# A change to a kernel

A Trainium2 kernel in raw Bass. Each change is traced through the code before it is run; then its result is given, and at the end why.

## The inputs

From the reference program:

~~~python
D_MODEL = 1024
BATCH = 1
SEQ = 256
DEPTH = 1
D_MIX = D_MODEL
ATTN_HEAD_DIM = 64
ATTN_HEADS = (D_MIX // 2) // ATTN_HEAD_DIM
ATTN_KV_HEADS = 2
ATTN_WIDTH = ATTN_HEADS * ATTN_HEAD_DIM
ATTN_KV_WIDTH = ATTN_KV_HEADS * ATTN_HEAD_DIM
WINDOW = 128
BLOCK = 128
ROPE_THETA = 10000.0
GLA_HEADS = 4
GLA_WIDTH = D_MIX - ATTN_WIDTH
GLA_DV = GLA_WIDTH // GLA_HEADS
GLA_DK = GLA_DV // 2
GLA_QK_WIDTH = GLA_HEADS * GLA_DK
GLA_GATE_RANK = 16
GLA_GATE_TAU = 16.0
GLA_CHUNK = 64
D_FF = 2816
PLE_DIM = 256
EPS = 1e-6
IN_SIZES = (ATTN_WIDTH, ATTN_KV_WIDTH, ATTN_KV_WIDTH,
            GLA_QK_WIDTH, GLA_QK_WIDTH, GLA_WIDTH, GLA_GATE_RANK, GLA_WIDTH)
D_IN = sum(IN_SIZES)
DEPTH_2 = 2
N_AB_LAYERS = (DEPTH_2 + 1) // 2
N_C_LAYERS = DEPTH_2 // 2
M_HEADS = 4
M_QK_DIM = 64
M_V_DIM = 128
M_CHUNK = 64
GATE_SOFTCAP = 15.0
G_HEADS = 4
G_K_DIM = 128
G_V_DIM = 128
G_CHUNK = 64
SHORT_CONV = 4
C_HEADS = 8
C_K_DIM = D_MODEL // C_HEADS
C_V_DIM = D_MODEL // C_HEADS
C_CHUNK = 32
def setup_inputs(seed=0):
    out = dict(first_inputs(seed))
    for name, value in second_inputs(seed + 1).items():
        if name != "x":
            out[name + "_2"] = value
    return out
def setup_inputs(seed=0):
    import zlib
    import numpy as np
    out = dict(_drawn_inputs(seed))
    spreads = {}
    factors = {'q_norm': 6.104,
     'k_norm': 5.215,
     'attn_sinks': 31.34,
     'ple_gate_norm': 3.801,
     'ffn_conv_b_2': 2.739}
    for name, (base, spread) in spreads.items():
        noise = np.random.default_rng([zlib.crc32(name.encode()), seed]).standard_normal(out[name].shape)
        drawn = base * np.exp(spread * noise) if base else spread * noise
        out[name] = __import__('jax').numpy.asarray(drawn.astype(out[name].dtype))
    for name, factor in factors.items():
        out[name] = (out[name] * factor).astype(out[name].dtype)
    return out
~~~

## The kernel

This version passes the check below. Parts that the changes do not touch are left out, as marked.

~~~python
from contextlib import ExitStack
import numpy as np
import concourse.bass as bass
from concourse import mybir
F32 = mybir.dt.float32
F32R = mybir.dt.float32r
U32 = mybir.dt.uint32
ALU = mybir.AluOpType
ACT = mybir.ActivationFunctionType
AX_X = mybir.AxisListType.X
P = 128
SEQ = 256
NT = SEQ // P
# ... lines 14 to 25 left out
PARTS = [("ffn0", 3 * GROUPS), ("mix0", 10), ("mix0o", 4), ("ffn1", 3 * GROUPS), ("emb", 1), ("ple", 4),
# ... lines 27 to 67 left out
def build(nc, A, out, numbered, stop=None):
    const_at, _ = shape_constants()
    ctx = ExitStack()
    with ctx:
        steps = Steps(nc, ctx, numbered)
        after = steps.after
# ... lines 74 to 89 left out
        arena = sb("arena", [P, 13824])
# ... lines 91 to 135 left out
        GAINS = [("ffn0", [A["ffn1_norm"][0]], "first_gain"), ("mix0", [A["mix_norm"][0]], "mix0.n11"),
                 ("ffn1", [A["ffn2_norm"][0]], "ffn1.n11"), ("emb", [A["ple_norm"][0]], "emb.e1"),
# ... lines 138 to 216 left out
        def ffn_loop(eng, body):
            body(0)
            with eng.Fori(1, GROUPS // 2 - 1) as i:
                body(i)
        def piece_of(p, shape):
            a, b = shape[0] // 2, shape[1]
            r = raw[:, (p // 2) % RING, (p % 2) * a * b:(p % 2 + 1) * a * b]
            return r, whi[:, p % RING, 0:a * b], wlo[:, p % RING, 0:a * b]
        def split_hi(act, p, shape=(4, 512), i=0):
            if p == 0:
                act.wait_ge(first_half_in, 32)
            elif p % 2 == 0 or p == 1:
                act.wait_ge(loaded[(p // 2) % RING], 32 * (p // 2 // RING + 1) + 32 * i)
            if not (isinstance(i, int) and p + 2 * RING * i < RING):
                act.wait_ge(used, p - RING + 1 + 2 * RING * i)
            r, hi, _ = piece_of(p, shape)
            nc.scalar.activation(hi, r, ACT.Copy).then_inc(hi_done, 1)
        def split_lo(dve, p, shape=(4, 512), i=0):
            dve.wait_ge(hi_done, p + 1 + 2 * RING * i)
            r, hi, lo = piece_of(p, shape)
            nc.vector.tensor_tensor(lo, r, hi.bitcast(F32), ALU.subtract).then_inc(lo_done, 1)
        def gate_piece(p):
            r, _, _ = piece_of(p, (8, 16))
            both = whi[:, p % RING, 0:128].rearrange("p (k h n) -> p k h n", k=4, h=2)
            return r.rearrange("p (k n) -> p k n", k=4), both[:, :, 0, :], both[:, :, 1, :]
        def split_gate_hi(act, p, m):
            if m == 0:
                act.wait_ge(loaded[(p // 2) % RING], 32 * (p // 2 // RING + 1))
            act.wait_ge(used, p - RING + 1)
            r, hi, _ = gate_piece(p)
            nc.scalar.activation(hi, r, ACT.Copy).then_inc(hi_done, 1)
        def split_gate_lo(dve, p, m):
            dve.wait_ge(hi_done, p + 1)
            r, hi, lo = gate_piece(p)
            nc.vector.tensor_tensor(lo, r, hi.bitcast(F32), ALU.subtract).then_inc(lo_done, 1)
        def weights(p, a, b):
            return (whi[:, p % RING, 0:a * b].rearrange("p (a b) -> p a b", a=a),
                    wlo[:, p % RING, 0:a * b].rearrange("p (a b) -> p a b", a=a))
        def three(pe_out, sh, sl, mh, ml, start, stop):
            nc.tensor.matmul(pe_out, sh, mh, start=start, stop=False, skip_group_check=True)
            nc.tensor.matmul(pe_out, sh, ml, start=False, stop=False, skip_group_check=True)
            return nc.tensor.matmul(pe_out, sl, mh, start=False, stop=stop, skip_group_check=True)
        def pe_turn(pe, X, t, b, to, tile, ready):
            pe.wait_ge(*after(ready))
            for c in range(4):
                last = nc.tensor.transpose(bank(to, c * P, P), tile[:, t, b * BANK + c * P:b * BANK + c * P + P], ident)
            last.then_inc(*steps.did("pe", f"{X}.T{t}{b}"))
        def turned(t, b, at):
            return (bank(at).rearrange("p (c t) -> p c t", c=4),
                    xh[:, 4 * b:4 * b + 4, t * P:t * P + P], xl[:, 4 * b:4 * b + 4, t * P:t * P + P])
        def act_turn(act, X, t, b, at):
            src, hi, _ = turned(t, b, at)
            act.wait_ge(*after(f"{X}.T{t}{b}"))
            nc.scalar.activation(hi, src, ACT.Copy).then_inc(*steps.did("act", f"{X}.xh{t}{b}"))
        def dve_turn(dve, X, t, b, at):
            src, hi, lo = turned(t, b, at)
            dve.wait_ge(*after(f"{X}.xh{t}{b}"))
            nc.vector.tensor_tensor(lo, src, hi.bitcast(F32), ALU.subtract).then_inc(*steps.did("dve", f"{X}.xl{t}{b}"))
        half_power = few.take(64)
        first_gain_rows = arena[0:KC, 8192:8192 + P]
        first_gain = few.take(KC)
        opening_dump = arena[:, 6144:8192].rearrange("p (t d) -> p t d", t=NT)
        def act_rstds(act, name, r, total, count):
            nc.scalar.activation(r, total, ACT.Ln, scale=1.0 / count, bias=eps_col).then_inc(*steps.did("act", f"{name}.log"))
            act.wait_ge(*after(f"{name}.log"))
            nc.scalar.activation(r, r, ACT.Exp, scale=-0.5).then_inc(*steps.did("act", name))
        def pool_rstd(pool, name, total, n, count, scratch):
            nc.gpsimd.tensor_scalar(scratch, total, 1.0 / count, EPS, ALU.mult, ALU.add)\
                .then_inc(*steps.did("pool", f"{name}.mean"))
            pool.wait_ge(*after(f"{name}.mean"))
            nc.gpsimd.tensor_tensor(scratch, scratch, half_power[:, 0:n], ALU.pow)\
                .then_inc(*steps.did("pool", name))
        ADD = {"ffn0": 0.5, "mix0o": 1.0, "ffn1": 0.5}
        POST = {"abo": "abp", "ffn2": "ffn2p", "hgo": "hgp", "ffn3": "ffn3p"}
        TILE_FIRST = ("mix0", "ple", "ab")
        ROWS_FIRST = ("ffn1", "ffn2", "hg", "ffn3")
        BANKS = [(t, b) for t in range(NT) for b in range(2)]
        sums = {}
        eps_col = few.take(1)
        def log_exp_table():
# ... lines 297 to 303 stand in the diff
            return sums[X]
        def cut(tile, t, b):
            return tile[:, t, b * BANK:b * BANK + BANK]
        def product_ready(prev, t, b):
            if (t, b) == (1, 1):
                return used, 2 * (first_slot[prev] + dict(PARTS)[prev])
            return after(f"{prev}.acc{t}{b}")
        def act_squares(act, src, total, t, b, done, dump=None):
            nc.scalar.activation(cut(nrm, t, b) if dump is None else dump, src, ACT.Square, scale=float(D) ** -0.5, accum_out=total[:, 2 * t + b:2 * t + b + 1])\
                .then_inc(*steps.did("act", done))
        def act_between(act, prev, X):
            post = prev in POST
            def product_squares(t, b):
                act.wait_ge(*product_ready(prev, t, b))
                dump = cut(nrm, t, b)
                if X and (t, b) == (1, 0):
                    act.wait_ge(*after(f"{prev}.p10"))
                    dump = bank(2)
                act_squares(act, bank(2 * t + b), row_sums(prev)[0], t, b, f"{prev}.ps{t}{b}", dump)
                if b == 0:
                    act_first_half(act, prev, "ps", t)
            def gate(t, b):
                act.wait_ge(*product_ready(prev, t, b))
                nc.scalar.activation(cut(sgm, t, b), bank(2 * t + b), ACT.Sigmoid).then_inc(*steps.did("act", f"ple.g{t}{b}"))
            def squares(t, b):
                wait_h(act, prev, t, b)
                act_squares(act, cut(h, t, b), row_sums(X)[0], t, b, f"{X}.ss{t}{b}")
                if b == 0 and prev != "ple":
                    act_first_half(act, X, "ss", t)
            def turn(t, b):
                act_turn(act, X, t, b, turn_bank(X, t, b))
            if prev != "ple":
                log_exp_table()
            if prev == "x":
                act_opening(act)
                return
            if post:
                product_squares(0, 0)
                product_squares(0, 1)
                act_rstd(act, prev, "ps", 0)
                if X:
                    first_pieces(split_hi, act, X, (2,))
                    squares(0, 0)
                    squares(0, 1)
                    act_rstd(act, X, "ss", 0)
                product_squares(1, 0)
                product_squares(1, 1)
                if X:
                    turn(0, 0)
                act_rstd(act, prev, "ps", 1)
                if X:
                    turn(0, 1)
                    first_pieces(split_hi, act, X, (3,))
                    squares(1, 0)
                    squares(1, 1)
                    act_rstd(act, X, "ss", 1)
            elif X in TILE_FIRST:
                if prev == "ple":
                    gate(0, 0)
                    gate(0, 1)
                squares(0, 0)
                squares(0, 1)
                if prev != "ple":
                    act_rstd(act, X, "ss", 0)
                if prev == "ple":
                    gate(1, 0)
                first_pieces(split_hi, act, X, (2,))
                if X == "ple":
                    squares(1, 0)
                turn(0, 0)
                if X == "mix0":
                    squares(1, 0)
                turn(0, 1)
                if prev == "ple":
                    gate(1, 1)
                    first_pieces(split_hi, act, X, (3,))
                if X == "ple":
                    squares(1, 1)
                    act_rstd(act, X, "ss", 1)
                    first_pieces(split_hi, act, X, (3,))
                    more_pieces(split_hi, act, X)
                    turn(1, 0)
                    turn(1, 1)
                    return
                if prev == "ple":
                    squares(1, 0)
                else:
                    first_pieces(split_hi, act, X, (3,))
                squares(1, 1)
# ... lines 393 to 398 stand in the diff
                act_rstd(act, X, "ss", 0)
                squares(1, 0)
                turn(0, 0)
                turn(0, 1)
                squares(1, 1)
                act_rstd(act, X, "ss", 1)
            if X:
                if X in ROWS_FIRST and not post:
                    first_pieces(split_hi, act, X, (2, 3))
                turn(1, 0)
                turn(1, 1)
        def wait_h(eng, prev, t, b):
            eng.wait_ge(*after(f"{prev}.h{t}{b}"))
        def act_opening(act):
            X = "ffn0"
            def high(t, b):
                act.wait_ge(*after(f"{X}.n{t}{b}"))
                _, hi, _ = turned(t, b, 0)
                nc.scalar.activation(hi, first_columns(t, b), ACT.Copy).then_inc(*steps.did("act", f"{X}.xh{t}{b}"))
            def squares(t, b):
                if b == 0:
                    act.wait_ge(x_in[t], 16)
                act_squares(act, cut(h, t, b), row_sums(X)[0], t, b, f"{X}.ss{t}{b}", cut(opening_dump, t, b))
            high(0, 0)
            first_pieces(split_hi, act, X, (0, 1))
            high(0, 1)
            squares(0, 0)
            first_pieces(split_hi, act, X, (2,))
            squares(0, 1)
            high(1, 0)
            high(1, 1)
            first_pieces(split_hi, act, X, (3,))
            squares(1, 0)
            squares(1, 1)
            for t in range(NT):
                act_first_half(act, X, "ss", t)
                act_rstd(act, X, "ss", t)
        def first_columns(t, b):
            return cut(nrm, t, b).rearrange("p (c t) -> p c t", c=4)
        def dve_opening(dve):
            X = "ffn0"
            def scaled(t, b):
                dve.wait_ge(*after(f"{X}.T{t}{b}"))
                nc.vector.tensor_tensor(first_columns(t, b), bank(turn_bank(X, t, b)).rearrange("p (c t) -> p c t", c=4),
                                        first_gain[:, 4 * b:4 * b + 4].unsqueeze(2).broadcast_to([P, 4, P]), ALU.mult)\
                    .then_inc(*steps.did("dve", f"{X}.n{t}{b}"))
            def low(t, b):
                dve.wait_ge(*after(f"{X}.xh{t}{b}"))
                _, hi, lo = turned(t, b, 0)
                nc.vector.tensor_tensor(lo, first_columns(t, b), hi.bitcast(F32), ALU.subtract)\
                    .then_inc(*steps.did("dve", f"{X}.xl{t}{b}"))
            dve.wait_ge(*after("first_gain.T"))
            nc.vector.tensor_copy(first_gain, bank(6, 0, KC)).then_inc(*steps.did("dve", "first_gain"))
            dve.wait_ge(*after("first_gain"))
            scaled(0, 0)
            scaled(0, 1)
            low(0, 0)
            first_pieces(split_lo, dve, X, (0, 1))
            low(0, 1)
            scaled(1, 0)
            scaled(1, 1)
            low(1, 0)
            first_pieces(split_lo, dve, X, (2,))
            low(1, 1)
            first_pieces(split_lo, dve, X, (3,))
        def pe_opening(pe, piece):
            X = "ffn0"
            pe.wait_ge(*after("zero_r"))
            pe.wait_ge(*after("hid_zero"))
            pe_idle_products(pe, 6, 4)
            pe.wait_ge(first_gain_in, 16)
            pe.wait_ge(ident_in, 16)
            nc.tensor.transpose(bank(6, 0, KC), first_gain_rows, ident[0:KC, 0:KC]).then_inc(*steps.did("pe", "first_gain.T"))
            def turn(t, b):
                for c in range(4):
                    last = nc.tensor.transpose(bank(turn_bank(X, t, b), c * P, P), h[:, t, b * BANK + c * P:b * BANK + c * P + P], ident)
                last.then_inc(*steps.did("pe", f"{X}.T{t}{b}"))
            pe.wait_ge(x_in[0], 16)
            turn(0, 0)
            turn(0, 1)
# ... lines 479 to 482 left out
            turn(1, 0)
            turn(1, 1)
# ... lines 485 to 494 left out
        def act_first_half(act, part, ss, t):
            total, r = row_sums(part)
            act.wait_ge(*after(f"{part}.{ss}{t}0"))
            nc.scalar.activation(r[:, t:t + 1], total[:, 2 * t:2 * t + 1], ACT.Identity, bias=eps_col)\
                .then_inc(*steps.did("act", f"{part}.{ss}m{t}"))
        def act_rstd(act, part, ss, t):
            total, r = row_sums(part)
            m = r[:, t:t + 1]
            act.wait_ge(*after(f"{part}.{ss}{t}1"))
            act.wait_ge(*after(f"{part}.{ss}m{t}"))
            nc.scalar.activation(m, total[:, 2 * t + 1:2 * t + 2], ACT.Ln, bias=m).then_inc(*steps.did("act", f"{part}.{ss}n{t}"))
            act.wait_ge(*after(f"{part}.{ss}n{t}"))
            nc.scalar.activation(m, m, ACT.Exp, scale=-0.5).then_inc(*steps.did("act", f"{part}.{ss}r{t}"))
        def pool_between(pool, prev, X):
            if prev != "ple":
                return
            total, r = row_sums(X)
            for t in range(NT):
                m = r[:, t:t + 1]
                pool.wait_ge(*after(f"{X}.ss{t}0"))
                nc.gpsimd.tensor_scalar(m, total[:, 2 * t:2 * t + 1], EPS, None, ALU.add).then_inc(*steps.did("pool", f"{X}.ssm{t}"))
                pool.wait_ge(*after(f"{X}.ss{t}1"))
# ... lines 517 to 520 left out
        def dve_between(dve, prev, X):
            post = prev in POST
            def product_gain(t, b):
# ... lines 524 to 528 left out
                nc.vector.tensor_tensor(cut(nrm, t, b), bank(2 * t + b), g[:, b * BANK:b * BANK + BANK], ALU.mult)\
                    .then_inc(*steps.did("dve", f"{prev}.p{t}{b}"))
            def gated(t, b):
                dve.wait_ge(*after(f"ple.g{t}{b}"))
                nc.vector.tensor_tensor(cut(sgm, t, b), cut(sgm, t, b), cut(emb, t, b), ALU.mult).then_inc(*steps.did("dve", f"ple.m{t}{b}"))
            def add(t, b):
                hh = cut(h, t, b)
                if prev in ADD:
                    dve.wait_ge(*product_ready(prev, t, b))
                    last = nc.vector.scalar_tensor_tensor(hh, bank(2 * t + b), ADD[prev], hh, ALU.mult, ALU.add)
                elif post:
                    dve.wait_ge(*after(f"{prev}.psr{t}"))
                    dve.wait_ge(*after(f"{prev}.p{t}{b}"))
                    last = nc.vector.scalar_tensor_tensor(hh, cut(nrm, t, b), row_sums(prev)[1][:, t:t + 1], hh, ALU.mult, ALU.add)
                else:
                    if (t, b) != (1, 0):
                        gated(t, b)
                    dve.wait_ge(*after(f"ple.m{t}{b}"))
                    last = nc.vector.tensor_tensor(hh, hh, cut(sgm, t, b), ALU.add)
                last.then_inc(*steps.did("dve", f"{prev}.h{t}{b}"))
            def normed(t, b):
                g = gain_of(dve, X)[:, b * BANK:b * BANK + BANK]
                if X in SCALED_LATE:
                    dve.wait_ge(*after(f"{prev}.h{t}{b}"))
                    nc.vector.tensor_tensor(cut(nrm, t, b), cut(h, t, b), g, ALU.mult).then_inc(*steps.did("dve", f"{X}.n{t}{b}"))
                    return
                dve.wait_ge(*after(f"{X}.ssr{t}"))
                nc.vector.scalar_tensor_tensor(cut(nrm, t, b), cut(h, t, b), row_sums(X)[1][:, t:t + 1],
                                               g, ALU.mult, ALU.mult)\
                    .then_inc(*steps.did("dve", f"{X}.n{t}{b}"))
            def turn(t, b):
                dve_turn(dve, X, t, b, turn_bank(X, t, b))
            if prev == "x":
                dve_opening(dve)
                return
            if post:
                product_gain(0, 0)
                product_gain(0, 1)
                add(0, 0)
                add(0, 1)
                if X:
                    first_pieces(split_lo, dve, X, (2,))
                product_gain(1, 0)
                if X:
                    normed(0, 0)
                    normed(0, 1)
                product_gain(1, 1)
                if X:
                    turn(0, 0)
                add(1, 0)
                add(1, 1)
                if X:
                    turn(0, 1)
                    first_pieces(split_lo, dve, X, (3,))
                    normed(1, 0)
                    normed(1, 1)
                    turn(1, 0)
                    turn(1, 1)
                return
            elif X in TILE_FIRST:
                add(0, 0)
                add(0, 1)
                normed(0, 0)
                normed(0, 1)
                if prev == "ple":
                    gated(1, 0)
                    turn(0, 0)
                    first_pieces(split_lo, dve, X, (2,))
                    turn(0, 1)
                    add(1, 0)
                    add(1, 1)
                else:
                    add(1, 0)
                    if X == "mix0":
                        turn(0, 0)
                        first_pieces(split_lo, dve, X, (2,))
                    else:
                        first_pieces(split_lo, dve, X, (2,))
                        turn(0, 0)
                    add(1, 1)
                    turn(0, 1)
                if X != "mix0":
                    first_pieces(split_lo, dve, X, (3,))
                normed(1, 0)
                normed(1, 1)
                if X == "mix0":
                    first_pieces(split_lo, dve, X, (3,))
# ... lines 616 to 621 stand in the diff
                add(0, 1)
                normed(0, 0)
                normed(0, 1)
                add(1, 0)
                turn(0, 0)
                add(1, 1)
            if X in ROWS_FIRST:
                turn(0, 1)
                normed(1, 0)
                normed(1, 1)
                first_pieces(split_lo, dve, X, (2,))
                turn(1, 0)
                turn(1, 1)
                first_pieces(split_lo, dve, X, (3,))
            elif X:
                normed(1, 0)
                normed(1, 1)
                turn(1, 0)
                turn(0, 1)
                turn(1, 1)
        EARLY_TURN = {"ffn0": 2, "mix0o": 2, "ffn1": 2, "ple": 3}
        def pe_turn_first(pe, X):
            for b in range(2):
                pe_turn(pe, X, 0, b, turn_bank(X, 0, b), nrm, f"{X}.n0{b}")
        def pe_turn_second(pe, X):
            for b in range(2):
                pe_turn(pe, X, 1, b, turn_bank(X, 1, b), nrm, f"{X}.n1{b}")
        IDLE_TURN = {"ffn1": 0, "ffn2": 4, "hg": 4, "ffn3": 4}
        IDLE_TURNED = {}
        IDLE_BANK = {"hg": (6, 2)}
        def pe_idle_products(pe, n, to):
            for _ in range(n):
                nc.tensor.matmul(bank(to), zero_r[:, :], hidh[:, 0, :, :], start=True, stop=True, skip_group_check=True)
        def pe_between(pe, X, piece=None):
            prev = dict((st, p) for p, st in steps_of)[X]
            if prev == "x":
                pe_opening(pe, piece)
                return
            if prev not in EARLY_TURN:
                pe_turn_first(pe, X)
            if X == "ple":
                pe_turn_second(pe, X)
                pe.wait_ge(*after("ple.xl01"))
                for k in range(4):
                    piece(0, k)
                wait_turned(pe, X, 1)
                for k in range(4):
                    piece(1, k)
                return
            if piece and X not in ROWS_FIRST:
                pe.wait_ge(*after(f"{X}.xl00"))
                piece(0, 0)
                piece(0, 1)
                pe.wait_ge(*after(f"{X}.xl01"))
                piece(0, 2)
            if X in ROWS_FIRST:
                pe_idle_products(pe, IDLE_TURN[X], 6 if X == "hg" else 4)
                pe.wait_ge(*after(f"{X}.xl00"))
                piece(0, 0)
                piece(0, 1)
                if prev in POST:
                    pe.wait_ge(*after(f"{X}.xl01"))
                    piece(0, 2)
                    pe_turn_second(pe, X)
                    piece(0, 3)
                    wait_turned(pe, X, 0)
                    piece(1, 0)
                    piece(1, 1)
                    wait_turned(pe, X, 1)
                    piece(1, 2)
                    piece(1, 3)
                    return
                pe_turn_second(pe, X)
                pe.wait_ge(*after(f"{X}.xl01"))
                piece(0, 2)
                wait_turned(pe, X, 0)
                piece(1, 0)
                piece(1, 1)
                piece(0, 3)
                wait_turned(pe, X, 1)
# ... lines 702 to 734 left out
        def pe_last_pieces(pe, X, p, parts, split=(), ready={}, turned=False):
# ... lines 736 to 745 left out
            for at, (t, b, n) in enumerate(order):
# ... lines 747 to 762 left out
                elif n == len(parts) - 1:
# ... lines 764 to 770 left out
        def pe_unit(pe, p, rows=(), columns=(), shape=(4, 512), which=(0, 1, 2, 3), tile=None, done=None):
            for k in which:
# ... lines 773 to 787 left out
                elif not done and tile != 0:
# ... lines 789 to 798 left out
        def pe_rows_piece(pe, n, t, k):
# ... lines 800 to 810 left out
            elif k == 3 and n >= 2:
# ... lines 812 to 893 left out
        def act_hidden(act, n, g, q, p, i, last_piece=None):
# ... lines 895 to 900 left out
            if n < 2 and f"ffn{n}" in SCALED_LATE:
                if first:
                    act.wait_ge(*after(f"ffn{n}.ssr1"))
                r = row_sums(f"ffn{n}")[1]
# ... lines 905 to 923 left out
        def dve_hidden(dve, n, g, q, i):
            G0 = n * GROUPS
            if n < 2:
                dve.wait_ge(sg_ready, g + G0 + 1)
                if f"ffn{n}" in SCALED_LATE:
                    r = row_sums(f"ffn{n}")[1]
# ... lines 930 to 965 left out
        def act_ffn(act, n, following):
# ... lines 967 to 996 left out
            first_pieces(split_hi, act, following, (0, 1))
            if n == 1:
                act_turn_p(act)
        def dve_ffn(dve, n, following):
# ... lines 1001 to 1032 left out
            first_pieces(split_lo, dve, following, (0, 1))
# ... lines 1034 to 1037 left out
        def more_pieces(split, eng, st):
            if st in ("ple", "ab"):
                first_pieces(split, eng, st, (4, 5))
        def first_pieces(split, eng, st, which):
            for k in which if st in stages else ():
                if st in ("ple", "ab"):
                    if st == "ple":
                        split(eng, 2 * first_slot["emb"] + k, (2, D))
                    elif k < 4:
                        split(eng, 2 * first_slot["ab"] + k, (4, 512))
                    else:
                        (split_gate_hi if split is split_hi else split_gate_lo)(eng, 2 * first_slot["ab"] + k, k - 4)
                else:
                    split(eng, 2 * first_slot[st] + k)
# ... lines 1052 to 1170 left out
        def dve_a_sums(dve, name):
# ... lines 1172 to 1174 left out
            nc.vector.tensor_reduce(s_rows[:, :, at], v.rearrange("p t (k d) -> p t k d", d=64), AX_X, ALU.add)\
                .then_inc(*steps.did("dve", f"a.ss{name}"))
# ... lines 1177 to 1385 left out
        def dve_level_l(dve, X, n, half, q, k, e, l, ready=()):
# ... lines 1387 to 1560 left out
        def act_mix0(act):
# ... lines 1562 to 1596 left out
            first_pieces(split_hi, act, "ffn1", (0, 1))
        def dve_mix0(dve):
# ... lines 1599 to 1640 left out
            first_pieces(split_lo, dve, "ffn1", (0, 1))
# ... lines 1642 to 1669 left out
        def act_ple(act):
            total = emb_sums[0]
            act.wait_ge(used, 2 * first_slot["ple"])
            for t in range(NT):
                nc.scalar.activation(rows(sgm[:, t, :]), made(t), ACT.Square, accum_out=total[:, t:t + 1])\
                    .then_inc(*steps.did("act", f"emb.ss{t}"))
            out_splits(split_hi, act, "ple", range(4, 8))
            act.wait_ge(*after("emb.ss1"))
            first_pieces(split_hi, act, "ab", (0, 1))
        emb_sums = few.take(NT), few.take(NT)
        def pool_ple(pool):
            total, r = emb_sums
            for t in range(NT):
                pool.wait_ge(*after(f"emb.ss{t}"))
                pool_rstd(pool, f"emb.r{t}", total[:, t:t + 1], 1, D, r[:, t:t + 1])
        def dve_ple(dve):
# ... lines 1686 to 1692 left out
            first_pieces(split_lo, dve, "ab", (0, 1))
# ... lines 1694 to 1927 left out
        def dve_m_sums(dve):
            dve.wait_ge(*after("m.sq"))
            nc.vector.tensor_reduce(m_ss, m_sq.rearrange("p (k d) -> p k d", d=P), AX_X, ALU.add).then_inc(*steps.did("dve", "m.ss"))
# ... lines 1931 to 1946 left out
        def dve_row_sums(dve, name, sq, ss):
            dve.wait_ge(*after(f"{name}.sq"))
            nc.vector.tensor_reduce(ss, sq.rearrange("p (k d) -> p k d", d=P), AX_X, ALU.add).then_inc(*steps.did("dve", f"{name}.ss"))
# ... lines 1950 to 1955 left out
        def pool_delta(pool):
            pool_delta_masks(pool)
            for name, ss, count, r in (("m", m_ss, P, m_r), ("dk", k_ss, 1, k_r), ("dq", q_ss, 1, q_r)):
                pool.wait_ge(*after(f"{name}.ss"))
                pool_rstd(pool, f"{name}.rr", ss, 8, count, r)
# ... lines 1961 to 2044 left out
        def pe_delta_level(pe, n, part):
            top, low = halves
            for t in range(NT):
                b = solved_bank(n, t, part)
                if part == 0:
# ... lines 2050 to 2057 left out
                    for x in range(4):
# ... lines 2059 to 2062 left out
                        elif n < LAST:
# ... lines 2064 to 2239 left out
        def act_ab(act):
# ... lines 2241 to 2268 left out
            act.wait_ge(*after("m.ss"))
# ... lines 2270 to 2272 left out
            act.wait_ge(*after("dk.ss"))
# ... lines 2274 to 2307 left out
            first_pieces(split_hi, act, "ffn2", (0, 1))
        def dve_ab(dve):
# ... lines 2310 to 2356 left out
            def between(n):
                if n < 2:
                    S("dg", (n + 2,))
                elif n < 4:
                    out_splits(split_lo, dve, "abo", (n - 2,))
                elif n == 4:
# ... lines 2363 to 2371 left out
            first_pieces(split_lo, dve, "ffn2", (0, 1))
# ... lines 2373 to 2447 left out
        def act_h_gate(act, u):
            act.wait_ge(used, hu(HG[u]) + 4)
            act.wait_ge(*after("h0.l7"))
            if u == 1:
                act.wait_ge(*after("ho0.ss"))
# ... lines 2453 to 2537 left out
        def act_h_rstd(act, u):
            act.wait_ge(*after(f"ho{u}.ss"))
# ... lines 2540 to 2542 left out
        def dve_h_sums(dve, u):
            dve.wait_ge(*after(f"ho{u}.sq"))
            nc.vector.tensor_reduce(h_ss[u], h_sq[u].rearrange("p (k d) -> p k d", d=P), AX_X, ALU.add).then_inc(*steps.did("dve", f"ho{u}.ss"))
# ... lines 2546 to 2588 left out
        def act_hg(act):
# ... lines 2590 to 2633 left out
            first_pieces(split_hi, act, "ffn3", (0, 1))
        def dve_hg(dve):
# ... lines 2636 to 2683 left out
            first_pieces(split_lo, dve, "ffn3", (0, 1))
# ... lines 2685 to 2742 left out
        STAGES = ["ffn0", "mix0", "ffn1", "ple", "ab", "ffn2", "hg", "ffn3"]
        stages = STAGES[:STAGES.index(stop) + 1] if stop else STAGES
        ENDS = dict(zip(STAGES, ["ffn0", "mix0o", "ffn1", "ple", "abo", "ffn2", "hgo", "ffn3"]))
# ... lines 2746 to 2750 left out
        def _(sp):
            for st in stages:
                if st.startswith("ffn"):
                    sp_ffn(sp, int(st[3]))
                elif st == "mix0":
# ... lines 2756 to 2761 left out
            for t, b in BANKS:
                sp.wait_ge(*after(f"{last}.h{t}{b}"))
                sp.dma_start(cut(o, t, b), cut(h, t, b)).then_inc(out_sem, 16)
            sp.wait_ge(out_sem, 64)
        @block.gpsimd
        def _(pool):
# ... lines 2768 to 2770 left out
            for prev, st in steps_of:
                pool_between(pool, prev, st)
                if st == "ffn0":
# ... lines 2774 to 2778 left out
                elif st in ("mix0", "ffn1", "ffn3"):
                    next_gain(pool, gains)
                elif st in ("ffn2", "hg"):
                    next_gain(pool, gains)
                    next_gain(pool, gains)
                if st == "ffn1":
# ... lines 2785 to 2797 left out
        def _(act):
            act_loads(act)
            act.wait_ge(*after("eps_col"))
            for prev, st in steps_of:
                act_between(act, prev, st)
                first_pieces(split_hi, act, st, LATE.get(prev, ()))
# ... lines 2804 to 2814 left out
        def _(dve):
# ... lines 2816 to 2819 left out
            for prev, st in steps_of:
                dve_between(dve, prev, st)
                first_pieces(split_lo, dve, st, LATE.get(prev, ()))
# ... lines 2823 to 2864 left out
~~~

## The check

Each version is built for the chip and then run in the instruction-level simulator with its race detector on. The run must end, and the outputs must be finite and agree with the reference within bounds. A version can fail by a data race, a semaphore race, a deadlock, NaN or inf, wrong values, a read of memory that it has not written, or a refusal by the build. The simulator fills memory that was never written with NaN and refuses most reads of bytes that still belong to an earlier tile.

## Change 1, to the kernel above

~~~diff
--- before.py
+++ after.py
@@ -297,7 +297,7 @@
             nc.scalar.preload_act_table_set("natural_log_exp_and_others")
         def turn_bank(X, t, b):
             return (4 if X == "hg" else 0) + 2 * t + b
-        SCALED_LATE = ("ffn0", )
+        SCALED_LATE = ("ffn0", "ffn1", )
         def row_sums(X):
             if X not in sums:
                 sums[X] = (few.take(4), few.take(NT))
@@ -393,6 +393,20 @@
                 if prev != "ple":
                     act_rstd(act, X, "ss", 1)
                 more_pieces(split_hi, act, X)
+            elif X in SCALED_LATE:
+                squares(0, 0)
+                turn(0, 0)
+                squares(0, 1)
+                turn(0, 1)
+                squares(1, 0)
+                first_pieces(split_hi, act, X, (2,))
+                squares(1, 1)
+                first_pieces(split_hi, act, X, (3,))
+                turn(1, 0)
+                turn(1, 1)
+                for t in range(NT):
+                    act_rstd(act, X, "ss", t)
+                return
             else:
                 squares(0, 0)
                 squares(0, 1)
@@ -616,6 +630,21 @@
                 more_pieces(split_lo, dve, X)
                 turn(1, 0)
                 turn(1, 1)
+                return
+            elif X in SCALED_LATE:
+                for b in range(2):
+                    add(0, b)
+                    normed(0, b)
+                add(1, 0)
+                normed(1, 0)
+                turn(0, 0)
+                turn(0, 1)
+                add(1, 1)
+                normed(1, 1)
+                first_pieces(split_lo, dve, X, (2,))
+                turn(1, 0)
+                turn(1, 1)
+                first_pieces(split_lo, dve, X, (3,))
                 return
             else:
                 add(0, 0)
~~~

### Trace

1. Hunks in diff order, no judgement.
 - Line 300: `SCALED_LATE` gains `"ffn1"`. This switches `normed` for ffn1, and the `n < 2 and f"ffn{n}" in SCALED_LATE` branches of `act_hidden` and `dve_hidden` for n = 1.
 - `act_between`: a new branch for X = ffn1. It touches `h`, `nrm` (through `act_squares`), `row_sums("ffn1")`, `xh`, PSUM banks 0 to 3 and weight pieces 2 and 3.
 - `dve_between`: a new branch for X = ffn1. It touches `h`, `nrm`, `xl`, banks 0 to 3 and pieces 2 and 3.

2. Which paths reach the new branches? ffn0 has prev `"x"`, and both functions return at `act_opening` and `dve_opening` before the branches. For ffn1, `EARLY_TURN` and `ADD` name the predecessor `mix0o`. It is not in `POST`, and ffn1 is not in `TILE_FIRST`. Only ffn1 therefore enters the new arms. The hg stage comes after a post-normed stage (`ffn2`) and ffn2 after `abo`, so both take `if post`. The branch selection is as intended.

3. DVE order for ffn1: add(0,0), normed(0,0), add(0,1), normed(0,1), add(1,0), normed(1,0), turn(0,0), turn(0,1), add(1,1), normed(1,1), piece 2 low, turn(1,0), turn(1,1), piece 3 low.
 `add` waits `product_ready` and writes `cut(h, t, b)`, incrementing for `mix0o.h{t}{b}`. `normed` now takes the first arm: `dve.wait_ge(*after(f"{prev}.h{t}{b}"))`, then a `tensor_tensor` of `cut(h, t, b)` with the gain into `cut(nrm, t, b)`. The same-engine read of `h` is guarded by that wait. Both inputs are full tiles, with no PSUM operand. The former wait on `ffn1.ssr{t}` is gone from this path.

4. ACT order: squares(0,0), turn(0,0), squares(0,1), turn(0,1), squares(1,0), piece 2 high, squares(1,1), piece 3 high, turn(1,0), turn(1,1), then `act_rstd` for t = 0 and 1.
 `squares` is `wait_h(act, prev, t, b)` followed by `act_squares(act, cut(h, t, b), row_sums(X)[0], t, b, f"{X}.ss{t}{b}")`. No dump is passed. Inside, the output operand is `cut(nrm, t, b) if dump is None else dump`. The ACTIVATE thus writes its full squared tile into `cut(nrm, t, b)` besides its accumulator.

5. Question: is that write to `nrm` ordered with the DVE's `normed` write to the same bytes? Take (0,0).
 - DVE: add(0,0) completes and `mix0o.h00` is reached. `normed(0,0)` waits for it and writes `cut(nrm,0,0)`.
 - ACT: `wait_h` waits for the same `mix0o.h00`, then writes h squared, scaled by 1/D, into `cut(nrm,0,0)`.
 Both are released by one event. Neither waits for `ffn1.ss00` nor for `ffn1.n00` before its write. In the old path the chain was squares, `act_rstd`, `ffn1.ssr0`, `normed`, which put the dump before the gained write. The new `normed` arm has dropped that link, and the `act_first_half` wait inside `squares` concerns only ACT itself.

6. Could another chain supply the order? `turn(0,0)` on ACT waits `ffn1.T00`, PE's `pe_turn` waits `ffn1.n00`, so ACT's turn follows normed(0,0). It stands after squares(0,0) in ACT's queue, so it does not delay that square. The other direction would need DVE to wait on something after `ss00`. Before normed(0,0), DVE waits here on mix0o products, h and the gain, none of which follows `ss00`. No chain exists for (0,0).

7. The other tiles, one trip each.
 - (0,1): squares(0,1) follows the wait on `T00`, which implies `n00`, not `n01`. DVE's normed(0,1) waits `h01`, not `ss01`. Unordered.
 - (1,0): squares(1,0) follows `T01`, implying `n01`. normed(1,0) comes before DVE's turns and waits `h10`, not `ss10`. Unordered.
 - (1,1): normed(1,1) follows DVE's turn(0,1), which waits `xh01`. squares(1,1) is later in ACT's queue and waits `h11`. Nothing joins it to `n11`. Unordered.
 All four tiles have two engines writing the same SBUF bytes.

8. The reader also suffers: PE transposes `nrm` tile (0,0) after `after("ffn1.n00")`, with no wait on `ss00`. PE's read therefore races the ACT dump too. If the dump lands last, PE reads squares in place of gained rows. The ffn0 opening avoids this by handing `act_squares` the buffer `cut(opening_dump, t, b)`; the ffn1 branch has no such argument. The Trainium skill's overview says engines run in parallel and synchronize only through semaphores, so nothing in hardware removes the conflict.

9. Deadlock check. DVE turn(0,0) waits `xh00`, which ACT makes after squares(0,0) and `T00`; PE makes `T00` from `n00`, already done. ACT squares(1,0) waits `h10`, which stands before DVE's turns. squares(1,1) waits `h11`, after DVE turn(0,1), which needs `xh01`, made before ACT reaches squares(1,1). `pe_turn_second` needs `n10` and `n11`, both before DVE turn(1,0). PE's `xl00` and `xl01` come from DVE turns made before add(1,1). Piece 2 and 3 highs wait on `used`, with the `RING` value in left-out lines, but the highs stood before turn(1,0) in the old order as well, and the new DVE keeps low 2 before turn(1,0) and low 3 after turn(1,1). No cycle shows in the printed lines.

10. PSUM. `turn_bank("ffn1", t, b)` is 2t + b, the bank that add(t,b) reads. `T{t}{b}` follows `n{t}{b}`, which follows `h{t}{b}`, so add has finished with the bank before the transpose writes it. `IDLE_TURN["ffn1"]` is 0, so no idle product writes bank 4. This part is clean.

11. The late scale. `act_hidden` waits `ffn1.ssr1` when `first`, and ssr0 precedes it on the same FIFO engine. `dve_hidden` waits `sg_ready`, which by its name ACT raises later. The scaling lines themselves are partly left out; the branch is already keyed by `n`, and `act_rstd` still fills both columns of `row_sums("ffn1")[1]`. No earlier failure appears there. No operand is illegal and no buffer grows.

12. Weighing. The one fault is the default dump in `act_squares`: ACT's write and DVE's `normed` write to `cut(nrm, t, b)`, released together by `mix0o.h{t}{b}`, with PE reading the same tile. It is present on every schedule as an unordered pair, whatever the timing, and the race detector meets it at the first ffn1 tile, before wrong values could reach an output. The forecast is a data race.

Verdict before the run: it fails with a data race (chance of passing: 3 in 100).

### Result

The version failed with a data race.

~~~text
RaceCondition: Single-core race (core 0)
WRITE(arena) without proper synchronization with prior op WRITE(arena) which is DVE instruction #261, but this WRITE is only synchronized with DVE instructions through #260.
Prior Instruction I-3381 : DVE TensorTensor wait:S[dve_done]>=116 out=[dt.float32@arena_set+11776:[[13824, 128], [1, 512]]] in=[dt.float32@h_set:[[2048, 128], [1, 512]], dt.float32@gain_set:[[2048, 128], [1, 512]]] op=AluOpType.mult  update:S[dve_done]++1
Current Instruction I-1349 : ACT Activation wait:S[dve_done]>=116 out=[dt.float32@arena_set+11776:[[13824, 128], [1, 512]], dt.float32@small_set+1126:[[1280, 128], [1, 1]]] in=[dt.float32@h_set:[[2048, 128], [1, 512]], 0, 0.03125, 0] func=ActivationFunctionType.Square  update:S[act_done]++1
~~~

## Trying a fix

Steps 5 to 8 found this fault: ACT I-1349 and DVE I-3381 both wait `dve_done>=116` and write arena+11776, tile (0,0) of `nrm`; ACT is synchronized only through DVE #260, not #261. `normed` must wait for the squares, which needs no free buffer and no `ffn1.ssr`.

~~~diff
--- before.py
+++ after.py
@@ -565,4 +565,5 @@
                 if X in SCALED_LATE:
                     dve.wait_ge(*after(f"{prev}.h{t}{b}"))
+                    dve.wait_ge(*after(f"{X}.ss{t}{b}"))
                     nc.vector.tensor_tensor(cut(nrm, t, b), cut(h, t, b), g, ALU.mult).then_inc(*steps.did("dve", f"{X}.n{t}{b}"))
                     return
~~~

Each dump now ends before `normed` overwrites its tile, and PE follows `normed`. The new risk is a cycle: `n11` now needs `ss11`, behind ACT's piece 2 high. The old order put highs 2 and 3 before `xh10`, so they likely need no ffn1 product. The other square waits need only earlier tiles. Earlier writes of `xh` and the left-out late-scale lines could hide a second fault, but a pass is more likely. Chance of passing: 80 in 100.

The patched version passed the check.

The run confirms that the added wait on `{X}.ss{t}{b}` closes the race without a deadlock; the patched version was not run on a chip. The patch cures the fault and keeps the late scale, but gives up overlap of ACT's square and DVE's gain product on one tile. A separate dump, as in `act_opening`, would be the other way, if a buffer is free at that point; the printed lines do not show whether one is. The forecast on piece 2 guessed at left-out lines.

## Why change 1 failed

Two engines that write the same bytes need a semaphore wait between them. The Trainium skill's overview says so: engines run in parallel, synchronize only through semaphores, and unsynced access to the same memory is a real hazard. Before the change, `normed` for ffn1 waited `after(f"{X}.ssr{t}")`, which follows both squares of that row. A chip would be exposed too (not run): PE could read squares.

The trace in hindsight. The forecast was right, by the right cause. Step 5 decided it: one event releases both writers of `cut(nrm, 0, 0)`.

The result settles tile (0,0). The other three tiles of step 7 and the PE read of step 8 follow from the code but are not named by the message. In the patched version each square precedes the `normed` write of its tile, and PE's transpose follows that write.

Step 9 on `RING` and step 11 on the late scale rested partly on left-out lines. The patched version adds one wait for each tile to the order of step 9 and leaves the code of step 11 alone, and it passed.

To carry over. When a change drops a wait on a statistic because scaling moves later, check whether that wait also ordered a throwaway full-size output, such as the dump of an accumulating activation, against the next writer of the same buffer.
